# A change to a kernel

A Trainium2 kernel in raw Bass. Each change is traced through the code before it is run; then its result is given, and at the end why.

## The inputs

From the reference program:

~~~python
D_MODEL = 1024
BATCH = 1
SEQ = 1024
DEPTH = 1
D_MIX = D_MODEL
HEAD_DIM = 64
D_HYENA = D_MIX // 2
D_FOURIER = D_MIX - D_HYENA
N_HYENA_HEADS = D_HYENA // HEAD_DIM
N_FOURIER_GROUPS = D_FOURIER // HEAD_DIM
N_MIX_HEADS = N_HYENA_HEADS + N_FOURIER_GROUPS
D_IN_PROJ = 3 * D_HYENA + D_FOURIER
SHORT_CONV = 3
FILTER_EMB = 33
FILTER_BANDS = (FILTER_EMB - 1) // 2
FILTER_ORDER = 64
N_INNER_MLPS = 2
DECAY_FAST_PCT = 0.3
DECAY_SLOW_PCT = 1.5
DECAY_TARGET = 1e-2
N_GROUPS = 4
EXPERTS_PER_GROUP = 8
N_EXPERTS = N_GROUPS * EXPERTS_PER_GROUP
TOP_K = 2
D_EXPERT = D_MODEL // 2
MOE_BLOCK = 128
EPS = 1e-6
CHUNK = 64
BAND_CHUNKS = 9
ATTN_HEADS = 8
ATTN_WIDTH = ATTN_HEADS * HEAD_DIM
POOL_WINDOWS = (2, 4, 8, 16)
POOL_GROUPS = len(POOL_WINDOWS)
POOL_WIDTH = D_MODEL // 2
POOL_GROUP_DIM = POOL_WIDTH // POOL_GROUPS
MAX_REL_DIST = 256
N_REL = 2 * MAX_REL_DIST + 1
D_FF = 2816
CONV_WIDTH = 3
N_BRANCH = 2
_drawn_inputs = setup_inputs
def setup_inputs(seed=0):
    out = dict(first_inputs(seed))
    for name, value in second_inputs(seed + 1).items():
        if name != "x":
            out[name + "_2"] = value
    return out
def setup_inputs(seed=0):
    import zlib
    import numpy as np
    out = dict(_drawn_inputs(seed))
    spreads = {}
    factors = {'f_b_in': 3.695,
     'f_freq': 3.945,
     'b_group': 5.377,
     'b_router': 4.203,
     'b_gate_2': 8.0,
     'rel_bias_2': 6.346,
     'conv_b_2': 6.838}
    for name, (base, spread) in spreads.items():
        noise = np.random.default_rng([zlib.crc32(name.encode()), seed]).standard_normal(out[name].shape)
        drawn = base * np.exp(spread * noise) if base else spread * noise
        out[name] = jnp.asarray(drawn.astype(out[name].dtype))
    for name, factor in factors.items():
        out[name] = (out[name] * factor).astype(out[name].dtype)
    return out
~~~

## The kernel

This version passes the check below. Parts that the changes do not touch are left out, as marked.

~~~python
from contextlib import ExitStack, contextmanager
import numpy as np
import concourse.bass as bass
from concourse import mybir
ALU = mybir.AluOpType
ACT = mybir.ActivationFunctionType
AX_X = mybir.AxisListType.X
F32 = mybir.dt.float32
I32 = mybir.dt.int32
F32R = mybir.dt.float32r
P = 128
SEQ = 1024
D = 1024
TT = SEQ // P
KT = D // P
BANK = 512
EPS = 1e-6
D_HYENA = 512
HT = D_HYENA // P
HEAD = 64
F_EMB = 33
F_BANDS = (F_EMB - 1) // 2
F_ORDER = 64
HALF = SEQ // 2
JT = HALF // P
TWO_PI = 2.0 * np.pi
QUART = HALF // 2
# ... lines 28 to 31 left out
CAP = 88
OVER = 2 * SEQ // (CAP + 1)
FULL_BLOCKS = (SEQ + CAP - 1) // CAP
BLOCKS = EXPERTS + OVER
# ... lines 36 to 65 left out
FT = D_FF // P
# ... lines 67 to 72 left out
COLS = {}
# ... lines 74 to 77 left out
    COLS[_name] = (_at, _n)
    _at += _n
N_COLS = _at
def col(params, name, i, rows=P):
    at, n = COLS[name]
    assert 0 <= i < n
    return params[0:rows, at + i:at + i + 1]
class Steps:
    def __init__(self, sem):
        self.sem = sem
        self.n = 0
    def end(self, instruction):
        self.n += 1
        instruction.then_inc(self.sem, 1)
    def wait(self, engine):
        engine.wait_ge(self.sem, self.n)
# ... lines 94 to 99 left out
    for _ in range(n):
        nc.tensor.matmul(out, m.ident[:], m.ones[:], start=True, stop=True)
class SplitRing:
    def __init__(self, nc, m, mem, name, slots, shape, raw, raw_in=None):
# ... lines 104 to 111 left out
    def load(self, engine, s, use, source, first=False):
# ... lines 113 to 115 left out
    def high(self, act, s, use, first=False):
# ... lines 117 to 128 left out
class WideProduct:
    def __init__(self, nc, m, mem, name, xT, weight, raw, raw_in, ps):
        def sb(part, shape):
            return mem.enter_context(nc.sbuf_tensor(f"{name}_{part}", shape, F32R))
        self.nc, self.xT, self.weight, self.raw, self.ps = nc, xT, weight, raw, ps
# ... lines 134 to 145 left out
    def weight_high(self, act, k):
        act.wait_ge(self.raw_in[k % 2], 16 * (k // 2 + 1))
        self.nc.scalar.activation(self.w[0][:, k, :], self.raw[k % 2], ACT.Copy).then_inc(self.w_high, 1)
# ... lines 149 to 176 left out
    rows = A["half_tables"][n, a * 2 * P:(a + 1) * 2 * P, 0:QUART]
    return rows.rearrange("(p s) f -> p s f", s=2)
# ... lines 179 to 184 stand in the diff
        self.w_mid = mem.enter_context(nc.sbuf_tensor("f_w_mid", [P, 2, F_ORDER], F32))
        self.lag_sum, self.lag_dif = (m.K[:, trig].rearrange("p a j c -> p (a j) c") for trig in range(2))
        self.pos, self.arg, self.turns, self.hid_mid = (self.lag_dif[:, i, :] for i in range(4))
        self.decay = m.res[:, 4:8, :].rearrange("p t (h c) -> p (t h) c", h=2)
        self.table = m.res[:, 4:8, :].rearrange("p n (a s f) -> p n a s f", a=2, s=2)
# ... lines 190 to 194 left out
        self.tab_in = [m.sem(f"filter_table_in{i}") for i in range(4)]
# ... lines 196 to 199 left out
        self.taps_read = m.sem("taps_read")
        self.taps_set = m.sem("taps_set")
# ... lines 202 to 289 stand in the diff
    split = gamma is not None
    with ExitStack() as mem:
        def sb(part, shape, dt=F32):
            return mem.enter_context(nc.sbuf_tensor(f"{name}_{part}", shape, dt))
        def sem(part):
            return m.sem(f"{name}_{part}")
# ... lines 296 to 302 left out
        ps = mem.enter_context(nc.psum_tensor(f"{name}_ps", [P, 2, KT, P], F32))
# ... lines 304 to 319 left out
        block = mem.enter_context(nc.Block())
# ... lines 321 to 350 left out
        def _(pool):
            if split:
                for t in range(TT):
                    pool.wait_ge(high_done, t + 1)
                    here = slice(t * P, (t + 1) * P)
                    nc.gpsimd.tensor_tensor(hT[1][:, :, here], full[:, t % 2, :, :], hT[0][:, :, here].bitcast(F32),
                                            ALU.subtract).then_inc(out_done, 1)
# ... lines 358 to 394 left out
        def _(pe):
            for t in range(TT):
                pe.wait_ge(scaled_done, t + 1)
                if t >= 2:
                    pe.wait_ge(full_done if split else out_done, t - 1)
                for k in range(KT):
                    last = nc.tensor.transpose(ps[:, t % 2, k, :], scaled[:, t % 2, k * P:(k + 1) * P], m.ident[:])
                last.then_inc(turned, 1)
                if tile_use is not None and t in tile_groups:
                    for done in tile_groups[t]:
                        pe.wait_ge(out_done, done + 1)
                        tile_use(pe, done)
# ... lines 407 to 430 left out
def project_first(nc, m, A, hT, filt):
    with ExitStack() as mem:
        sem = m.sem
# ... lines 434 to 440 stand in the diff
        ps = mem.enter_context(nc.psum_tensor("proj_ps", [P, PAIRS, 2, BANK], F32))
        filter_ps = mem.enter_context(nc.psum_tensor("taps_ps", [P, 2, BANK], F32))
# ... lines 443 to 446 left out
        steps = Steps(sem("proj_steps"))
# ... lines 448 to 462 left out
        block = mem.enter_context(nc.Block())
# ... lines 464 to 466 left out
        def _(sp):
# ... lines 468 to 473 left out
            sp.dma_start(m.params[:], A["params"]).then_inc(params_in, 16)
# ... lines 475 to 500 left out
        def _(pe):
# ... lines 502 to 516 left out
            def mlp(layer):
# ... lines 518 to 521 left out
                for n in range(2):
                    at = n * F_ORDER
                    if layer == 0:
                        w, data = filt.w_in[at:at + F_EMB, :], filt.pos[at:at + F_EMB, :]
                    else:
                        w, data = filt.w_mid[at:at + F_ORDER, layer - 1, :], (filt.hid, filt.hid_mid)[layer - 1][at:at + F_ORDER, :]
# ... lines 528 to 550 left out
            for c in range(COUNT):
# ... lines 552 to 556 left out
                product_part(c, 1, range(KT)).then_inc(ring.used[c % S], 1)
                if MLP_AFTER <= c < MLP_AFTER + 3:
# ... lines 559 to 564 stand in the diff
                act.wait_ge(full_done, t + 1)
                nc.scalar.activation(hT[0][:, :, t * P:(t + 1) * P], full[:, t % 2, :, :], ACT.Copy).then_inc(high_done, 1)
# ... lines 567 to 581 left out
            for c in range(COUNT):
# ... lines 583 to 585 left out
                if c < 3 * HT:
                    if c >= 2 * HT + 2:
                        act.wait_ge(proj_out, c - 1)
                    nc.scalar.activation(tile_target(c).rearrange("p (h c) -> p h c", h=2), ps[:, c % PAIRS, :, :],
                                         ACT.Identity, bias=col(m.params, "conv_b", c),
                                         scale=col(m.params, "conv_w", 3 * HT + c)).then_inc(centre, 1)
# ... lines 592 to 621 left out
        def _(dve):
            def turn_out(t):
# ... lines 624 to 627 left out
                scale = m.params[:, at:at + KT].unsqueeze(2).to_broadcast([P, KT, P])
# ... lines 629 to 645 left out
            def lags(n):
# ... lines 647 to 655 left out
                if n == 0:
                    steps.end(nc.vector.memset(filt.taps[0:1, 0, 1, :], 0.0))
                    steps.wait(dve)
                nc.vector.tensor_tensor(filt.lag_sum[:, n, :], taps[:, 0, :], taps[:, 1, :], ALU.add).then_inc(filt.taps_set, 1)
                nc.vector.tensor_tensor(filt.lag_dif[:, n, :], taps[:, 0, :], taps[:, 1, :], ALU.subtract).then_inc(filt.lags_done, 1)
# ... lines 661 to 663 left out
            for t in range(TT):
                dve.wait_ge(rms_done, t + 1)
                nc.vector.reciprocal(rstd[:, t:t + 1], rms[:, t:t + 1]).then_inc(rstd_done, 1)
# ... lines 667 to 674 left out
            for c in range(COUNT):
# ... lines 676 to 679 left out
                if c >= 3 * HT:
                    if c == 3 * HT:
# ... lines 682 to 687 stand in the diff
                steps.end(nc.vector.scalar_tensor_tensor(out=into[:, 1:SEQ], in0=raw[:, 0:SEQ - 1],
                                                         scalar=col(m.params, "conv_w", c), in1=into[:, 1:SEQ],
                                                         op0=ALU.mult, op1=ALU.add))
                steps.wait(dve)
# ... lines 692 to 694 left out
                if c >= 2 * HT:
                    steps.end(last)
                    steps.wait(dve)
                    last = nc.vector.tensor_tensor(m.zT[:, c % HT, :], m.zT[:, c % HT, :], conv[:, c % 2, :], ALU.mult)
                last.then_inc(proj_out, 1)
                if MLP_AFTER <= c < MLP_AFTER + 3:
# ... lines 701 to 707 stand in the diff
        sem = m.sem
        SLOTS = 4
        pair = sb("pair", [P, 2 * P])
        znat = sb("znat", [P, 2 * JT, D_HYENA])
        U = sb("U", [P, 2, 2, JT, BANK])
        folded = sb("folded", [P, 2, HT, 2, QUART])
        chan = sb("chan", [P, 2, 2, HT, 2 * P])
        table = sb("mix_table", [P, SLOTS, HALF])
        mids = sb("mids", [P, 2, HT])
# ... lines 717 to 728 stand in the diff
        z_turned = sem("z_turned")
        z_kept = sem("z_kept")
        later_kept = sem("mix_later_kept")
        split_done = sem("mix_split_done")
        fold_done = sem("fold_done")
        chan_mm = sem("chan_mm")
        chan_kept = sem("chan_kept")
        mid_mm = sem("mid_mm")
        mid_kept = sem("mid_kept")
# ... lines 738 to 744 stand in the diff
        def table_tile(n):
            if n < DFT:
                g, a = n // 2, n % 2
                return quarter_rows(A, 2 * (g % 2) + g // 2, a)
            if n < BACK:
                par, a, trig = (n - DFT) // 4, (n - DFT) // 2 % 2, n % 2
                return A["dft_tables"][2 * par + trig, a * P:(a + 1) * P, :]
            f, par, trig = (n - BACK) // 4, (n - BACK) // 2 % 2, n % 2
            return A["back_tables"][par, trig, f * P:(f + 1) * P, :]
        def place(n):
            here = table[:, n % SLOTS, :]
# ... lines 756 to 763 stand in the diff
        def _(sp):
            for n in range(N_TILES):
                if n >= SLOTS:
                    sp.wait_ge(tab_used, n - SLOTS + 1)
                sp.dma_start(place(n), table_tile(n)).then_inc(tab_in[n % SLOTS], 16)
                if n >= BACK + 2:
                    if n == BACK + 2:
                        sp.wait_ge(v_done, 2)
                    load_w_out(sp, n - (BACK + 2))
                if n == 1:
                    sp.dma_start(pair[:], A["pair_table"].rearrange("p t c -> p (t c)")).then_inc(pair_in, 16)
            for k in range(N_TILES - (BACK + 2), KT):
                load_w_out(sp, k)
        @block.tensor
        def _(pe):
            def arrived(n):
                pe.wait_ge(tab_in[n % SLOTS], 16 * (n // SLOTS + 1))
            def channel_transform(par):
                pe.wait_ge(fold_done, par + 1)
                for a in range(2):
                    if par:
                        pe.wait_ge(chan_kept, a + 1)
                    for c in range(HT):
                        for trig in range(2):
                            at = (c % 2) * 2 * P + trig * P
                            last = nc.tensor.matmul(ps[:, 2 * a + c // 2, at:at + P],
# ... lines 790 to 795 stand in the diff
                for c in range(HT):
                    at = BANK * (n % 2) + residue(n)
# ... lines 798 to 800 left out
            pe.wait_ge(z_kept, 2 * JT)
            for g in range(4):
                if g >= 2:
                    pe.wait_ge(split_done, g - 1)
                for a in range(2):
                    n = 2 * g + a
                    arrived(n)
                    for phase in range(2):
                        for f in range(2):
                            at = phase * QUART + f * P
# ... lines 811 to 825 stand in the diff
                for a in range(2):
                    for trig in range(2):
                        n = DFT + (par * 2 + a) * 2 + trig
                        arrived(n)
                        for c in range(HT):
                            last = nc.tensor.matmul(ps[:, 4 * (1 - par) + c, :], chan[:, par, a, c, trig * P:(trig + 1) * P],
                                                    table[:, n % SLOTS, :], start=(a == 0 and trig == 0),
# ... lines 833 to 838 stand in the diff
                    for trig in range(2):
                        n = BACK + f * 4 + par * 2 + trig
                        arrived(n)
                        for phase in range(2):
                            for c in range(HT):
# ... lines 844 to 850 stand in the diff
        def _(act):
            def keep_chan(n):
                act.wait_ge(chan_mm, n + 1)
                par, a = n // 2, n % 2
                nc.scalar.activation(chan[:, par, a, :, :].rearrange("p (b c) n -> p b (c n)", b=2),
                                     ps[:, 2 * a:2 * a + 2, :], ACT.Copy).then_inc(chan_kept, 1)
            for n in range(2 * JT):
                act.wait_ge(z_turned, n + 1)
                nc.scalar.activation(znat[:, n, :], ps[:, n % 4, :], ACT.Copy).then_inc(z_kept, 1)
            for g in range(4):
                act.wait_ge(tab_used, 2 * g + 2)
                if g >= 2:
# ... lines 863 to 876 stand in the diff
                for i in range(2):
                    nc.scalar.activation(four_low[:, c, i:HALF:2], ps[:, 4 + c, i:HALF:2], ACT.Identity,
                                         bias=mids[:, i, c:c + 1]).then_inc(four_kept, 1)
            act.wait_ge(tab_used, DFT + 8)
            nc.scalar.activation(four_high, ps[:, 0:4, :], ACT.Copy).then_inc(four_kept, 1)
# ... lines 882 to 887 stand in the diff
                last = nc.gpsimd.tensor_tensor(folded[:, trig, :, 0, 1:QUART], given[:, :, 2:HALF:2],
                                               given[:, :, SEQ - 2:HALF:-2], op)
            last.then_inc(fold_done, 1)
            for trig, op in enumerate((ALU.add, ALU.subtract)):
                last = nc.gpsimd.tensor_tensor(folded[:, trig, :, 1, :], given[:, :, 1:HALF:2],
                                               given[:, :, SEQ - 1:HALF:-2], op)
# ... lines 894 to 906 stand in the diff
                par, trig = g // 2, g % 2
                dve.wait_ge(later_kept, g + 1)
# ... lines 909 to 911 left out
                if par:
                    nc.vector.tensor_tensor(into[:, 1 - trig, 2:4, :], here, other, ALU.subtract).then_inc(split_done, 1)
                else:
                    first, second = (other, here) if trig else (here, other)
                    nc.vector.tensor_tensor(into[:, trig, 2:4, :], first, second, ALU.subtract).then_inc(split_done, 1)
            dve.wait_ge(split_done, 4)
# ... lines 918 to 925 stand in the diff
                    last = nc.vector.tensor_tensor(terms[:, :, i, :], U[:, a, :, f, :], m.K[:, b, :, f, :], ALU.mult)
                steps.end(last)
                steps.wait(dve)
# ... lines 929 to 931 left out
                steps.wait(dve)
# ... lines 933 to 935 left out
                steps.wait(dve)
# ... lines 937 to 947 left out
            given = m.mixT[:, HT:2 * HT, :]
# ... lines 949 to 967 stand in the diff
            return mem.enter_context(nc.sbuf_tensor(name, shape, dt))
        sem = m.sem
# ... lines 970 to 1021 left out
        block = mem.enter_context(nc.Block())
# ... lines 1023 to 1039 left out
        def _(pool):
            for c in range(KT):
                if c >= 2:
                    pool.wait_ge(mean_mm[1], c - 1)
                nc.gpsimd.tensor_tensor(sq[:, 2 + c % 2, :], m.mixT[:, c, BANK:SEQ], m.mixT[:, c, BANK:SEQ], ALU.mult) \
                    .then_inc(squared[1], 1)
# ... lines 1046 to 1167 left out
        def _(dve):
# ... lines 1169 to 1193 left out
            def norm(t):
                dve.wait_ge(tile_rms, t + 1)
                nc.vector.reciprocal(norm_rstd[:, t:t + 1], rms[:, t:t + 1]).then_inc(tile_rstd, 1)
# ... lines 1197 to 1226 left out
def first_mixer(nc, m, A):
    m.w_out_in = [m.sem(f"w_out_in{k}") for k in range(KT)]
# ... lines 1229 to 1242 stand in the diff
        def sb(name, shape, dt=F32):
            return mem.enter_context(nc.sbuf_tensor(name, shape, dt))
        self.w = sb("router_w", [P, KT, NL])
        self.b = sb("router_b", [P, NL])
        self.before = sb("before", [P, P])
# ... lines 1248 to 1262 left out
class ExpertWeights:
# ... lines 1264 to 1290 left out
    def high(self, act, n):
# ... lines 1292 to 1296 left out
    def rest(self, dve, n):
# ... lines 1298 to 1303 left out
class Rows:
    SLOTS = 3
    def __init__(self, nc, m, mem):
        self.nc, self.m = nc, m
        self.data = mem.enter_context(nc.sbuf_tensor("rows", [CAP, self.SLOTS, D], F32))
# ... lines 1309 to 1315 left out
        def sb(name, shape, dt=F32):
            return mem.enter_context(nc.sbuf_tensor(name, shape, dt))
        sem = m.sem
        before, idx, limits, ps = router.before, router.idx, router.limits, router.ps
# ... lines 1320 to 1327 left out
        first = sb("first", [P, TT])
# ... lines 1329 to 1351 left out
        second = sb("second_slot", [CAP, BLOCKS])
# ... lines 1353 to 1363 left out
        steps = Steps(sem("route_steps"))
        block = mem.enter_context(nc.Block())
        @block.sync
        def _(sp):
            for n in range(RAW_SLOTS):
                weights.load(sp, n)
        @block.tensor
        def _(pe):
            pe.wait_ge(pairs_done, 1)
            nc.tensor.matmul(ps[:, 1, 0:(TT + 1) * EXPERTS], m.ones[:], earlier[:].rearrange("p t e -> p (t e)"),
                             start=True, stop=False)
            last = nc.tensor.matmul(ps[:, 1, 0:TT * EXPERTS], before[:], both[:].rearrange("p t e -> p (t e)"),
                                    start=False, stop=True)
            last.then_inc(rank_mm, 1)
            pe.wait_ge(places_done, 1)
            for slot in range(2):
                for t in range(TT):
                    last = nc.tensor.matmul(ps[0:CAP, 0, 0:BLOCKS], at_row[:, slot, t, :], in_block[:, slot, t, :],
                                            start=(slot == 0 and t == 0), stop=(slot == 1 and t == TT - 1))
            last.then_inc(list_mm, 1)
        @block.gpsimd
        def _(pool):
            nc.gpsimd.memset(rows.data[:], 0.0).then_inc(rows.blank, 1)
            pool.wait_ge(rows.blank, 1)
            pool.wait_ge(ids_done, 1)
            for b in range(rows.SLOTS):
                rows.take(pool, b, m.row_ids[:, b:b + 1])
        @block.scalar
        def _(act):
            act.wait_ge(gdiff_done, 1)
            nc.scalar.activation(gexp[:], gdiff[:], ACT.Exp).then_inc(gexp_done, 1)
            act.wait_ge(diff_done, 1)
            nc.scalar.activation(ratio[:], diff[:], ACT.Exp).then_inc(ratio_done, 1)
            for n in range(SPLIT_SLOTS - 1):
                weights.high(act, n)
# ... lines 1399 to 1506 left out
        def sb(name, shape, dt=F32):
            return mem.enter_context(nc.sbuf_tensor(name, shape, dt))
        sem = m.sem
        S = 2
# ... lines 1511 to 1541 left out
        block = mem.enter_context(nc.Block())
# ... lines 1543 to 1820 left out
        def sb(name, shape, dt=F32):
            return mem.enter_context(nc.sbuf_tensor(name, shape, dt))
        sem = m.sem
# ... lines 1824 to 1836 left out
        steps = Steps(sem("combine_steps"))
        block = mem.enter_context(nc.Block())
        @block.sync
        def _(sp):
            count = sp.value_load(m.over_table[0:1, OVER:OVER + 1], min_val=0, max_val=OVER)
            sp.wait_ge(m.y_out[1], 16 * (EXPERTS // 2))
            sp.wait_ge(m.y_out[0], (count + EXPERTS // 2) * 16)
            sp.sem_inc(waited_rows, 1)
            for t in range(TT):
                if t == 1:
                    sp.dma_start(g_row[:], A["final_g"].to_broadcast([P, D])).then_inc(g_in, 16)
                if t >= BUF:
                    sp.wait_ge(summed, t - BUF + 1)
                for slot in range(2):
                    at = slot * SEQ + t * P
                    sp.dma_start(y[:, t % BUF, slot, :], m.y_dram[at:at + P, :]).then_inc(y_in[t % BUF], 16)
        @block.scalar
        def _(act):
            for t in range(TT):
                act.wait_ge(summed, t + 1)
                if t:
                    act.wait_ge(squared, t)
                nc.scalar.activation(squares[:], m.res[:, t, :], ACT.Square, accum_out=sums[:, t:t + 1]) \
                    .then_inc(squared, 1)
                act.wait_ge(squared, t + 1)
                nc.scalar.activation(rms[:, t:t + 1], sums[:, t:t + 1], ACT.Sqrt, bias=m.eps[:], scale=1.0 / D) \
                    .then_inc(rms_done, 1)
# ... lines 1864 to 1905 left out
        sem = m.sem
        S = 2
# ... lines 1908 to 1918 left out
        ps = mem.enter_context(nc.psum_tensor("qkvu_ps", [P, 4, 2, BANK], F32))
# ... lines 1920 to 1925 left out
        block = mem.enter_context(nc.Block())
# ... lines 1927 to 2076 left out
        def sb(name, shape, dt=F32):
            return mem.enter_context(nc.sbuf_tensor(name, shape, dt))
        sem = m.sem
# ... lines 2080 to 2089 left out
        scale = sb("inv_across", [P, 2, P])
# ... lines 2091 to 2104 left out
        block = mem.enter_context(nc.Block())
# ... lines 2106 to 2108 left out
        def _(sp):
            for s in range(2):
                at = (4 * ATT // P + s * KT) * P
                sp.dma_start(m.gates_raw[s], A["w_in_2"][0].rearrange("(k p) n -> p k n", p=P)[:, :, at:at + P]) \
                    .then_inc(m.gates_in[s], 16)
# ... lines 2114 to 2190 left out
        def _(pool):
            for n in range(N):
                pool.wait_ge(inv_done, n + 1)
                if n >= 2:
                    pool.wait_ge(pv_mm, n - 1)
                for h in range(2):
                    last = nc.gpsimd.tensor_scalar(spread[:, n % 2, h, :], m.ones[:, 0:HEAD], inv[:, n, h:h + 1], None, ALU.mult)
                last.then_inc(spread_done, 1)
# ... lines 2199 to 2228 left out
        def sb(name, shape, dt=F32):
            return mem.enter_context(nc.sbuf_tensor(name, shape, dt))
        sem = m.sem
        S = 2
# ... lines 2233 to 2242 left out
        data = (m.attT, m.poolT)
# ... lines 2244 to 2256 left out
        block = mem.enter_context(nc.Block())
# ... lines 2258 to 2375 left out
        def sb(part, shape):
            return mem.enter_context(nc.sbuf_tensor(f"{name}_{part}", shape, F32))
# ... lines 2378 to 2415 left out
        sem = m.sem
        norm = PostNorm(nc, m, mem, "mix_post", m.res)
        ps = mem.enter_context(nc.psum_tensor("w_o_ps", [P, 2, 2, BANK], F32))
# ... lines 2419 to 2430 left out
        block = mem.enter_context(nc.Block())
# ... lines 2432 to 2542 left out
        if given in (self.T1, self.T2, self.T3):
# ... lines 2544 to 2569 left out
def ffn_up(nc, m, A, blocks, up, pieces):
    with ExitStack() as mem:
        def sb(name, shape, dt=F32):
            return mem.enter_context(nc.sbuf_tensor(name, shape, dt))
        sem = m.sem
        H = KT // 2
        SLOTS = 10
        AHEAD = 8
        flat = m.res[:].rearrange("p t d -> p (t d)")
# ... lines 2579 to 2587 left out
        ps = mem.enter_context(nc.psum_tensor("up_ps", [P, 8, BANK], F32))
# ... lines 2589 to 2600 left out
        block = mem.enter_context(nc.Block())
# ... lines 2602 to 2606 left out
        GIVEN = {"P1": TokenBlocks.B11, "P2": TokenBlocks.B21, "P3": TokenBlocks.B22, "P4": TokenBlocks.T4,
# ... lines 2608 to 2778 left out
class DownPieces:
    SLOTS = 3
# ... lines 2781 to 2790 left out
def ffn_down(nc, m, A, pieces):
    with ExitStack() as mem:
        sem = m.sem
        S = pieces.SLOTS
        QUAD = 4
        N = 2 * FT
        res = mem.enter_context(nc.sbuf_tensor("final_res", [P, TT, D], F32))
# ... lines 2798 to 2802 left out
        ps = mem.enter_context(nc.psum_tensor("down_ps", [P, QUAD, 2, BANK], F32))
# ... lines 2804 to 2807 left out
        block = mem.enter_context(nc.Block())
        @block.sync
        def _(sp):
            for n in range(S, N):
                sp.wait_ge(x_rest_done, n - S + 1)
                sp.wait_ge(ring.rest_done[n % S], n // S)
                pieces.load(sp, n)
                if n == S:
                    sp.dma_start(norm.gamma[:], A["norm_ffn_post_2"].to_broadcast([P, D])).then_inc(norm.gamma_in, 16)
                    sp.dma_start(res[:], m.res_dram.rearrange("(t p) d -> p t d", p=P)).then_inc(norm.res_in, 16)
            for t in range(TT):
                sp.wait_ge(norm.added, t + 1)
                sp.dma_start(A["out"][0, t * P:(t + 1) * P, :], res[:, t, :]).then_inc(stored, 16)
            sp.wait_ge(stored, 16 * TT)
# ... lines 2822 to 2888 left out
def second_block(nc, m, A):
# ... lines 2890 to 2893 left out
    with ExitStack() as mem:
        m.mix_at = nc.sbuf_base + -nc.sbuf_base % 32
        m.mixT = mem.enter_context(nc.sbuf_tensor("mixT2", [P, KT, SEQ], F32))
        with ExitStack() as mem2:
            def sb(name, shape, dt=F32):
                return mem2.enter_context(nc.sbuf_tensor(name, shape, dt))
# ... lines 2900 to 2905 left out
            with nc.sbuf_tensor("v", [P, TT, ATT], F32) as m.v:
# ... lines 2907 to 2940 left out
class Shared:
    def __init__(self, nc, ctx):
        def sb(name, shape, dt=F32):
            return ctx.enter_context(nc.sbuf_tensor(name, shape, dt))
        self.sem = nc.alloc_semaphore
        self.params = sb("params", [P, N_COLS])
# ... lines 2947 to 2952 stand in the diff
        self.eps_set = self.sem("eps_set")
# ... lines 2954 to 2960 left out
        def sem(name):
            made.append(nc.alloc_semaphore(name))
            return made[-1]
        self.sem = sem
        yield
        self.sem = whole
        nc.clear_and_free_semaphores(made)
        nc.all_engine_barrier()
def _tables():
# ... lines 2970 to 2973 left out
    trig = np.stack([np.cos(angle[:HALF]), np.cos(angle[HALF:]), np.sin(angle[:HALF]), np.sin(angle[HALF:])])
    back = trig.reshape(2, 2, HALF, HALF).transpose(1, 0, 3, 2) / SEQ
    whole = 2 * np.pi / SEQ * np.outer(split, np.arange(HALF, dtype=np.float64))
    scale = 1.0 / np.sqrt(SEQ * HEAD)
# ... lines 2978 to 2995 left out
    before = np.triu(np.ones((P, P)), 1)
# ... lines 2997 to 3031 left out
    arrays, A = {}, {}
    for name, a in _laid_out(inputs).items():
        arrays[f"in_{name}_dram"] = a
        A[name] = nc.dram_tensor(f"in_{name}_dram", a.shape, mybir.dt.from_np(a.dtype), kind="ExternalInput").ap()
# ... lines 3036 to 3039 left out
~~~

## The check

Each version is built for the chip and then run in the instruction-level simulator with its race detector on. The run must end, and the outputs must be finite and agree with the reference within bounds. A version can fail by a data race, a semaphore race, a deadlock, NaN or inf, wrong values, a read of memory that it has not written, or a refusal by the build. The simulator fills memory that was never written with NaN and refuses most reads of bytes that still belong to an earlier tile.

## Change 1, to the kernel above

~~~diff
--- before.py
+++ after.py
@@ -179,6 +179,7 @@
 class Filter:
     def __init__(self, nc, m, mem):
         assert 2 * F_ORDER == P
+        self.size = mem.enter_context(nc.sbuf_tensor("filter_size", [P, D_HYENA], F32))
         self.w_out = mem.enter_context(nc.sbuf_tensor("f_w_out", [P, 2 * D_HYENA], F32))
         self.hid = mem.enter_context(nc.sbuf_tensor("filter_hid", [P, BANK], F32))
         self.w_in = mem.enter_context(nc.sbuf_tensor("f_w_in", [P, F_ORDER], F32))
@@ -202,88 +203,7 @@
         self.lags_done = m.sem("lags_done")
         self.abs_done = m.sem("abs_done")
         self.size_step = m.sem("size_step")
-def filter_spectrum(nc, m, A, filt):
-    with ExitStack() as mem:
-        def sb(name, shape, dt=F32):
-            return mem.enter_context(nc.sbuf_tensor(name, shape, dt))
-        sem = m.sem
-        lag_sum, lag_dif, table, tab_in = filt.lag_sum, filt.lag_dif, filt.table, filt.tab_in
-        lag_neg = sb("lag_neg", [P, 2, 2, D_HYENA])
-        later = sb("filter_later", [P, 2, BANK])
-        even_part = sb("even_part", [P, JT, BANK])
-        ps = mem.enter_context(nc.psum_tensor("filter_ps", [P, 8, BANK], F32))
-        spec_mm = sem("spec_mm")
-        norm_mm = sem("norm_mm")
-        norm_done = sem("norm_done")
-        neg_done = sem("lag_neg_done")
-        later_kept = sem("filter_later_kept")
-        even_done = sem("filter_even_done")
-        spec_done = sem("spec_done")
-        block = mem.enter_context(nc.Block())
-        @block.tensor
-        def _(pe):
-            def even(trig):
-                pe.wait_ge(tab_in[2 * trig], 32)
-                data = lag_dif if trig else lag_sum
-                for a in range(2):
-                    for phase in range(2):
-                        for f in range(2):
-                            last = nc.tensor.matmul(ps[:, 2 * phase + f, :], table[:, 2 * trig, a, phase, f * P:(f + 1) * P],
-                                                    data[:, 2 * phase + a, :], start=(a == 0), stop=(a == 1))
-                last.then_inc(spec_mm, 1)
-            def odd(trig):
-                data = lag_dif if trig else lag_sum
-                for mirror in range(2):
-                    turn = trig ^ mirror
-                    pe.wait_ge(tab_in[2 * turn + 1], 32)
-                    for a in range(2):
-                        for phase in range(2):
-                            given = lag_neg[:, trig, a, :] if mirror and phase else data[:, JT + 2 * phase + a, :]
-                            for f in range(2):
-                                last = nc.tensor.matmul(ps[:, 4 + 2 * mirror + f, :],
-                                                        table[:, 2 * turn + 1, a, phase, f * P:(f + 1) * P], given,
-                                                        start=(a == 0 and phase == 0), stop=(a == 1 and phase == 1))
-                last.then_inc(spec_mm, 1)
-            pe.wait_ge(filt.lags_done, 2 * JT)
-            even(0)
-            pe.wait_ge(filt.size_step, 2 * 2 * JT + 1)
-            for c in range(HT):
-                last = nc.tensor.matmul(ps[:, 6, c:c + 1], filt.size[:, c * P:(c + 1) * P], m.ones[:, 0:1],
-                                        start=True, stop=True)
-            last.then_inc(norm_mm, 1)
-            pe.wait_ge(norm_done, 1)
-            pe.wait_ge(neg_done, 2)
-            odd(0)
-            pe.wait_ge(even_done, 1)
-            even(1)
-            pe.wait_ge(spec_done, 1)
-            odd(1)
-        @block.scalar
-        def _(act):
-            for trig, data in enumerate((lag_sum, lag_dif)):
-                nc.scalar.activation(lag_neg[:, trig, :, :], data[:, 2 * JT - 2:2 * JT, :], ACT.Copy, scale=-1.0) \
-                    .then_inc(neg_done, 1)
-            for trig in range(2):
-                act.wait_ge(spec_mm, 2 * trig + 1)
-                if trig:
-                    act.wait_ge(even_done, 1)
-                nc.scalar.activation(later[:], ps[:, 2:4, :], ACT.Copy).then_inc(later_kept, 1)
-        @block.vector
-        def _(dve):
-            dve.wait_ge(norm_mm, 1)
-            nc.vector.reciprocal(m.inv_size[:], ps[:, 6, 0:HT]).then_inc(norm_done, 1)
-            for trig in range(2):
-                dve.wait_ge(later_kept, trig + 1)
-                if trig:
-                    dve.wait_ge(spec_done, 1)
-                nc.vector.tensor_tensor(even_part[:, 0:2, :], ps[:, 0:2, :], later[:], ALU.add)
-                first, second = (later[:], ps[:, 0:2, :]) if trig else (ps[:, 0:2, :], later[:])
-                nc.vector.tensor_tensor(even_part[:, 2:4, :], first, second, ALU.subtract).then_inc(even_done, 1)
-                dve.wait_ge(even_done, trig + 1)
-                dve.wait_ge(spec_mm, 2 * trig + 2)
-                nc.vector.tensor_tensor(m.K[:, trig, 0, :, :], even_part[:], ps[:, 4:8, :], ALU.add)
-                nc.vector.tensor_tensor(m.K[:, trig, 1, :, :], even_part[:], ps[:, 4:8, :], ALU.subtract) \
-                    .then_inc(spec_done, 1)
+        self.size_mm = m.sem("filter_size_mm")
 def norm_to_T(nc, m, name, hT, gamma=None, gamma_row=None, rows_out=None, x_ready=None, res_out=None,
               loads_before=None, loads_after=None, tile_use=None,
               scratch=None, next_ring=None):
@@ -434,7 +354,7 @@
         S = 2
         PAIRS = 3
         COUNT = 4 * HT
-        MLP_AFTER, TAPS_AFTER = 1, 4
+        MLP_AFTER, TAPS_AFTER, SIZE_AFTER = 1, 4, 13
         conv = m.res[:, S:S + 2, :]
         ring = SplitRing(nc, m, mem, "proj_w", S, [KT, P], [m.res[:, s, :].rearrange("p (k c) -> p k c", k=KT) for s in range(S)])
         weights = A["w_in"][0].rearrange("(k p) n -> p k n", p=P)
@@ -559,6 +479,12 @@
                     mlp(c - MLP_AFTER)
                 if TAPS_AFTER <= c < TAPS_AFTER + 2 * JT:
                     taps(c - TAPS_AFTER)
+                if c == SIZE_AFTER:
+                    pe.wait_ge(filt.size_step, 2 * 2 * JT + 1)
+                    for n in range(HT):
+                        last = nc.tensor.matmul(filter_ps[:, 0, n:n + 1], filt.size[:, n * P:(n + 1) * P], m.ones[:, 0:1],
+                                                start=True, stop=True)
+                    last.then_inc(filt.size_mm, 1)
         @block.scalar
         def _(act):
             def leave(t):
@@ -682,6 +608,11 @@
                         dve.wait_ge(filt.lags_done, 2 * JT)
                         dve.wait_ge(filt.size_step, 2 * 2 * JT + 1)
                     nc.vector.tensor_copy(m.mixT[:, c - 2 * HT, :], raw).then_inc(proj_out, 1)
+                    if c == SIZE_AFTER + 1:
+                        dve.wait_ge(filt.size_mm, 1)
+                        at, n = COLS["f_bias"]
+                        nc.vector.reciprocal(m.inv_size[:], filter_ps[:, 0, 0:HT])
+                        nc.vector.tensor_tensor(m.bias_size[:], filter_ps[:, 0, 0:HT], m.params[:, at:at + n], ALU.mult)
                     continue
                 into = tile_target(c)
                 dve.wait_ge(centre, c + 1)
@@ -701,7 +632,7 @@
                     mlp_argument(c - MLP_AFTER)
                 if TAPS_AFTER <= c < TAPS_AFTER + 2 * JT:
                     lags(c - TAPS_AFTER)
-def transform_mixes(nc, m, A):
+def transform_mixes(nc, m, A, filt):
     with ExitStack() as mem:
         def sb(name, shape, dt=F32):
             return mem.enter_context(nc.sbuf_tensor(name, shape, dt))
@@ -717,12 +648,22 @@
         ps = mem.enter_context(nc.psum_tensor("mix_ps", [P, 8, BANK], F32))
         flat = m.res[:].rearrange("p t d -> p (t d)")
         even_part = flat[:, 0:4 * SEQ].rearrange("p (g f c) -> p g f c", g=2, c=BANK)
-        odd_part = flat[:, 4 * SEQ:8 * SEQ].rearrange("p (g f c) -> p g f c", g=2, c=BANK)
+        odd_part = folded[:].rearrange("p a h q n -> p a (h q n)").rearrange("p g (f c) -> p g f c", c=BANK)
         V = flat.rearrange("p (g r f c) -> p g r f c", g=2, r=4, c=BANK)
         w_out_raw = m.K[:].rearrange("p a b f c -> p (a b f c)").rearrange("p (n c) -> p n c", c=SEQ)
         later = chan[:, 1, :, :, :].rearrange("p a h n -> p a (h n)").rearrange("p a (b n) -> p a b n", b=2)
         four_low = folded[:, 0, :, :, :].rearrange("p h q n -> p h (q n)")
         four_high = folded[:, 1, :, :, :].rearrange("p h q n -> p h (q n)")
+        lag_sum, lag_dif, spec_table = filt.lag_sum, filt.lag_dif, filt.table
+        lag_neg = chan[:, 0, :, :, :].rearrange("p a h n -> p a (h n)").rearrange("p a (b n) -> p a b n", b=2)
+        spec_even = chan[:, 1, :, :, :].rearrange("p a h n -> p a (h n)").rearrange("p a (b n) -> p (a b) n", b=2)
+        spec_later = znat[:, 0:2, :]
+        spec_mm = sem("spec_mm")
+        neg_done = sem("lag_neg_done")
+        spec_later_kept = sem("spec_later_kept")
+        spec_even_done = sem("spec_even_done")
+        spec_done = sem("spec_done")
+        U_done = sem("mix_U_done")
         pair_in = sem("pair_in")
         tab_in = [sem(f"mix_table_in{i}") for i in range(SLOTS)]
         tab_used = sem("mix_table_used")
@@ -738,7 +679,6 @@
         v_done = sem("v_done")
         four_kept = sem("four_kept")
         bias_done = sem("bias_done")
-        z_done = sem("z_done")
         steps = Steps(sem("mix_steps"))
         DFT, BACK, N_TILES = 2 * JT, 4 * JT, 6 * JT
         block = mem.enter_context(nc.Block())
@@ -756,8 +696,6 @@
             return here.rearrange("p (s f) -> p s f", s=2) if n < DFT else here
         def load_w_out(sp, k):
             sp.dma_start(w_out_raw[:, k, :], A["w_out"][0, k * P:(k + 1) * P, :]).then_inc(m.w_out_in[k], 16)
-        def gated_by_pool(n):
-            return n < 2 * HT - 1 and n % 2 == 0
         def of_parity(data, c, par):
             return data[:, c, :].rearrange("p (i s q) -> p q s i", s=2, q=2)[:, par]
         @block.sync
@@ -790,6 +728,28 @@
                                                     folded[:, trig, c, par, a * P:(a + 1) * P],
                                                     pair[:, trig * P:(trig + 1) * P], start=True, stop=True)
                     last.then_inc(chan_mm, 1)
+            def even(trig):
+                pe.wait_ge(filt.tab_in[2 * trig], 32)
+                data = lag_dif if trig else lag_sum
+                for a in range(2):
+                    for phase in range(2):
+                        for f in range(2):
+                            last = nc.tensor.matmul(ps[:, 2 * phase + f, :], spec_table[:, 2 * trig, a, phase, f * P:(f + 1) * P],
+                                                    data[:, 2 * phase + a, :], start=(a == 0), stop=(a == 1))
+                last.then_inc(spec_mm, 1)
+            def odd(trig):
+                data = lag_dif if trig else lag_sum
+                for mirror in range(2):
+                    turn = trig ^ mirror
+                    pe.wait_ge(filt.tab_in[2 * turn + 1], 32)
+                    for a in range(2):
+                        for phase in range(2):
+                            given = lag_neg[:, trig, a, :] if mirror and phase else data[:, JT + 2 * phase + a, :]
+                            for f in range(2):
+                                last = nc.tensor.matmul(ps[:, 4 + 2 * mirror + f, :],
+                                                        spec_table[:, 2 * turn + 1, a, phase, f * P:(f + 1) * P], given,
+                                                        start=(a == 0 and phase == 0), stop=(a == 1 and phase == 1))
+                last.then_inc(spec_mm, 1)
             for n in range(2 * JT):
                 if n >= 4:
                     pe.wait_ge(z_kept, n - 3)
@@ -811,15 +771,25 @@
                             last = nc.tensor.matmul(ps[:, 4 * (g % 2) + 2 * phase + f, :], table[:, n % SLOTS, at:at + P],
                                                     znat[:, JT * (g // 2) + 2 * phase + a, :], start=(a == 0), stop=(a == 1))
                     last.then_inc(tab_used, 1)
+            pe.wait_ge(filt.lags_done, 2 * JT)
+            pe.wait_ge(split_done, 3)
+            even(0)
+            pe.wait_ge(split_done, 4)
+            pe.wait_ge(neg_done, 2)
+            odd(0)
+            pe.wait_ge(spec_even_done, 1)
+            even(1)
+            pe.wait_ge(spec_done, 1)
+            odd(1)
             pe.wait_ge(pair_in, 16)
-            pe.wait_ge(split_done, 3)
+            pe.wait_ge(spec_even_done, 2)
             channel_transform(0)
-            pe.wait_ge(split_done, 4)
+            channel_transform(1)
+            pe.wait_ge(spec_done, 2)
             for c in range(HT):
                 last = nc.tensor.matmul(ps[:, 4, c:c + 1], pair[:, 0:P], m.mixT[:, HT + c, HALF:HALF + 1],
                                         start=True, stop=True)
             last.then_inc(mid_mm, 1)
-            channel_transform(1)
             pe.wait_ge(mid_kept, 2)
             for par in range(2):
                 pe.wait_ge(chan_kept, 2 * par + 2)
@@ -833,6 +803,11 @@
                                                     stop=(a == 1 and trig == 1))
                         last.then_inc(tab_used, 1)
             pe.wait_ge(four_kept, 2 * HT + 1)
+            pe.wait_ge(bias_done, HT)
+            for c in range(HT):
+                for par in range(2):
+                    nc.tensor.matmul(ps[:, 2 * c + par, :].rearrange("p (s i) -> p s i", s=2), m.ident[:], of_parity(m.zT, c, par),
+                                     start=True, stop=False)
             for f in range(2):
                 pe.wait_ge(v_done, f + 1)
                 for par in range(2):
@@ -844,7 +819,7 @@
                                 last = nc.tensor.matmul(ps[:, 2 * c + par, phase * QUART:(phase + 1) * QUART],
                                                         V[:, trig, par + 2 * phase, f, c * P:(c + 1) * P],
                                                         table[:, n % SLOTS, phase:HALF:2],
-                                                        start=(f == 0 and trig == 0 and phase == 0),
+                                                        start=False,
                                                         stop=(f == 1 and trig == 1 and phase == 1))
                         last.then_inc(tab_used, 1)
         @block.scalar
@@ -863,14 +838,21 @@
                     act.wait_ge(split_done, g - 1)
                 at = 4 * (g % 2) + 2
                 nc.scalar.activation(later[:, g % 2], ps[:, at:at + 2, :], ACT.Copy).then_inc(later_kept, 1)
-            keep_chan(0)
-            keep_chan(1)
+            act.wait_ge(filt.lags_done, 2 * JT)
+            for trig, data in enumerate((lag_sum, lag_dif)):
+                nc.scalar.activation(lag_neg[:, trig, :, :], data[:, 2 * JT - 2:2 * JT, :], ACT.Copy, scale=-1.0) \
+                    .then_inc(neg_done, 1)
+            for trig in range(2):
+                act.wait_ge(spec_mm, 2 * trig + 1)
+                if trig:
+                    act.wait_ge(spec_even_done, 1)
+                nc.scalar.activation(spec_later, ps[:, 2:4, :], ACT.Copy).then_inc(spec_later_kept, 1)
+            act.wait_ge(spec_mm, 4)
+            for n in range(4):
+                keep_chan(n)
             act.wait_ge(mid_mm, 1)
             for i in range(2):
                 nc.scalar.activation(mids[:, i, :], ps[:, 4, 0:HT], ACT.Copy, scale=float((1 - 2 * i) / np.sqrt(SEQ * HEAD))).then_inc(mid_kept, 1)
-            act.wait_ge(split_done, 4)
-            keep_chan(2)
-            keep_chan(3)
             act.wait_ge(mid_kept, 2)
             act.wait_ge(tab_used, DFT + 4)
             for c in range(HT):
@@ -882,6 +864,7 @@
         @block.gpsimd
         def _(pool):
             given = m.mixT[:, HT:2 * HT, :]
+            pool.wait_ge(U_done, 1)
             nc.gpsimd.tensor_copy(folded[:, 0, :, 0, 0:1], given[:, :, 0:1])
             nc.gpsimd.memset(folded[:, 1, :, 0, 0:1], 0.0)
             for trig, op in enumerate((ALU.add, ALU.subtract)):
@@ -894,13 +877,8 @@
             last.then_inc(fold_done, 1)
             pool.wait_ge(z_turned, 2 * JT)
             for c in range(HT):
-                nc.gpsimd.tensor_scalar(m.zT[:, c, :], m.zT[:, c, :], col(m.params, "f_bias", c), None, ALU.mult) \
+                nc.gpsimd.tensor_scalar(m.zT[:, c, :], m.zT[:, c, :], m.bias_size[:, c:c + 1], None, ALU.mult) \
                     .then_inc(bias_done, 1)
-            for n in range(2 * HT):
-                if gated_by_pool(n):
-                    pool.wait_ge(z_done, n + 1)
-                    x0 = of_parity(m.mixT, n % HT, n // HT)
-                    nc.gpsimd.tensor_tensor(x0, x0, of_parity(m.zT, n % HT, n // HT), ALU.mult)
         @block.vector
         def _(dve):
             for g in range(4):
@@ -918,8 +896,20 @@
             for trig in range(2):
                 nc.vector.tensor_tensor(U[:, trig, 0, :, :], even_part[:, trig], odd_part[:, trig], ALU.add)
                 last = nc.vector.tensor_tensor(U[:, trig, 1, :, :], even_part[:, trig], odd_part[:, trig], ALU.subtract)
-            steps.end(last)
-            steps.wait(dve)
+            last.then_inc(U_done, 1)
+            dve.wait_ge(U_done, 1)
+            for trig in range(2):
+                dve.wait_ge(spec_later_kept, trig + 1)
+                if trig:
+                    dve.wait_ge(spec_done, 1)
+                nc.vector.tensor_tensor(spec_even[:, 0:2, :], ps[:, 0:2, :], spec_later, ALU.add)
+                first, second = (spec_later, ps[:, 0:2, :]) if trig else (ps[:, 0:2, :], spec_later)
+                nc.vector.tensor_tensor(spec_even[:, 2:4, :], first, second, ALU.subtract).then_inc(spec_even_done, 1)
+                dve.wait_ge(spec_even_done, trig + 1)
+                dve.wait_ge(spec_mm, 2 * trig + 2)
+                nc.vector.tensor_tensor(m.K[:, trig, 0, :, :], spec_even, ps[:, 4:8, :], ALU.add)
+                nc.vector.tensor_tensor(m.K[:, trig, 1, :, :], spec_even, ps[:, 4:8, :], ALU.subtract).then_inc(spec_done, 1)
+            dve.wait_ge(spec_done, 2)
             terms = znat[:].rearrange("p (q i) c -> p q i c", q=2)
             def filtered(f):
                 for i, (a, b) in enumerate(((0, 0), (1, 1), (0, 1), (1, 0))):
@@ -949,19 +939,13 @@
             dve.wait_ge(four_kept, 2 * HT + 1)
             nc.vector.tensor_tensor(given[:, :, 0:HALF], four_low, four_high, ALU.add)
             nc.vector.tensor_tensor(given[:, :, HALF:SEQ], four_low, four_high, ALU.subtract)
-            dve.wait_ge(bias_done, HT)
             for par in range(2):
                 dve.wait_ge(tab_used, BACK + 4 + 2 * (par + 1))
                 for c in range(HT):
-                    n = par * HT + c
-                    z = of_parity(m.zT, c, par)
+                    x0 = of_parity(m.mixT, c, par)
                     nc.vector.scalar_tensor_tensor(
-                        out=z, in0=ps[:, 2 * c + par, :].rearrange("p (s i) -> p s i", s=2), scalar=m.inv_size[:, c:c + 1],
-                        in1=z, op0=ALU.mult, op1=ALU.add).then_inc(z_done, 1)
-                    if not gated_by_pool(n):
-                        dve.wait_ge(z_done, n + 1)
-                        x0 = of_parity(m.mixT, c, par)
-                        nc.vector.tensor_tensor(x0, x0, z, ALU.mult)
+                        out=x0, in0=ps[:, 2 * c + par, :].rearrange("p (s i) -> p s i", s=2), scalar=m.inv_size[:, c:c + 1],
+                        in1=x0, op0=ALU.mult, op1=ALU.mult)
 def head_norm_route(nc, m, A):
     with ExitStack() as mem:
         def sb(name, shape, dt=F32):
@@ -1229,14 +1213,11 @@
     with nc.sbuf_tensor("K", [P, 2, 2, JT, BANK], F32) as m.K:
         with nc.sbuf_tensor("mixT", [P, KT, SEQ], F32) as m.mixT:
             with nc.sbuf_tensor("zT", [P, HT, SEQ], F32) as m.zT:
-                with nc.sbuf_tensor("filter_size", [P, D_HYENA], F32) as size:
-                    with nc.sbuf_tensor("hT1_high", [P, KT, SEQ], F32R) as high, \
-                            nc.sbuf_tensor("hT1_rest", [P, KT, SEQ], F32R) as rest, ExitStack() as mem:
-                        filt = Filter(nc, m, mem)
-                        filt.size = size
-                        project_first(nc, m, A, (high, rest), filt)
-                    filter_spectrum(nc, m, A, filt)
-                transform_mixes(nc, m, A)
+                with nc.sbuf_tensor("hT1_high", [P, KT, SEQ], F32R) as high, \
+                        nc.sbuf_tensor("hT1_rest", [P, KT, SEQ], F32R) as rest, ExitStack() as mem:
+                    filt = Filter(nc, m, mem)
+                    project_first(nc, m, A, (high, rest), filt)
+                transform_mixes(nc, m, A, filt)
             head_norm_route(nc, m, A)
 class Router:
     def __init__(self, nc, m, mem):
@@ -2947,6 +2928,7 @@
         self.ident = sb("ident", [P, P])
         self.ones = sb("ones", [P, P])
         self.inv_size = sb("inv_size", [P, HT])
+        self.bias_size = sb("bias_size", [P, HT])
         self.eps = sb("eps", [P, 1])
         self.res_at = nc.sbuf_base + -nc.sbuf_base % 32
         self.res = sb("res", [P, TT, D])
~~~

### Trace

1. The hunks, in order.
- `Filter` now allocates `filter_size` [P, 512] and makes the semaphore `filter_size_mm`. `filter_spectrum` is removed.
- `project_first`: `SIZE_AFTER = 13`. PE writes `filter_ps[:, 0, 0:4]` at c = 13. DVE computes `m.inv_size` and `m.bias_size` at c = 14.
- `transform_mixes` takes `filt`. `odd_part` moves into `folded`, `lag_neg` into `chan[:, 0]`, `spec_even` into `chan[:, 1]`, and `spec_later` into `znat[:, 0:2]`. Six semaphores are added, and `z_done` and `gated_by_pool` go.
- PE: `even` and `odd` run before both channel transforms, the mid matmuls follow, and identity matmuls seed the eight banks.
- ACT: makes `lag_neg` and `spec_later`, then runs all four `keep_chan` calls together.
- Pool: waits for `U_done`, scales by `bias_size`, and loses its gating loop.
- DVE: builds the spectrum after U, and the final gate is one instruction.
- `first_mixer` drops a nesting level. `Shared` gains `bias_size` [P, 4].

2. Is the size matmul safe in `filter_ps` bank 0? `taps` runs for c = 4..11, so no tap matmul follows c = 11. PE waits `filt.size_step` >= 17, and DVE waits for the same value at c = 12, so the count is reachable. `proj_ps` takes 3*2 = 6 banks and `taps_ps` 2, so banks are disjoint. DVE at c = 14 waits `size_mm` >= 1; PE issued that increment at c = 13, before product 14. Each DVE instruction has one PSUM input. `f_bias` was indexed with c < HT in Pool's scaling before the change; its width n is in a left-out line. `inv_size` and `bias_size` are next read in a later block. Nothing fails here on the printed lines.

3. Does anything freed get read in `transform_mixes`? `lag_sum` and `lag_dif` are `m.K[:, 0]` and `m.K[:, 1]`, and `table` is `m.res[:, 4:8]`; both owners are still open. `filt.size` is consumed in `project_first`. The first writer of res[:, 4:8] here is now V, because `odd_part` left it. V is written after `dve.wait_ge(spec_done, 2)`, which follows `spec_mm` 4, the last table read. That closes.

4. `odd_part`: `folded` is [P, 2, 4, 2, 256], so each g has 2048 floats, viewed as 4 x 512. DVE writes and reads it, then `last.then_inc(U_done, 1)`. Pool's first write to `folded` comes after `pool.wait_ge(U_done, 1)`. Ordered.

5. PSUM in the spectrum. `even(0)` writes banks 0..3 after `split_done` 3, which covers g = 2, whose banks are 0..3. `odd(0)` writes 4..7 after `split_done` 4. `even(1)` waits for `spec_even_done` 1; DVE has read banks 0:2 by then and had waited for ACT's read of 2:4. `odd(1)` waits for `spec_done` 1. `channel_transform(0)` writes banks `2 * a + c // 2` = 0..3 after `spec_even_done` 2, while DVE may still read 4..7, which are different banks. The mid matmul in bank 4 waits for `spec_done` 2. No bank conflict.

6. K overwritten in place: DVE writes `m.K[:, 0]` after `spec_mm` 2, when `even(0)` and `odd(0)` are complete. ACT's two reads for `lag_neg` are before `neg_done` 2, which PE awaited before `odd(0)`. For trig = 1 the writes follow `spec_mm` 4. Closed.

7. `lag_neg` in `chan[:, 0]`: ACT overwrites it in `keep_chan(0)` and `keep_chan(1)` (par = 0). PE's last read is in `odd(1)`, and `act.wait_ge(spec_mm, 4)` covers it. `spec_later` in `znat` is first written after `spec_mm` 1, behind all PE reads of `znat`; its second write waits for `spec_even_done` 1. Both are ordered.

8. `chan[:, 1]` now has three tenants. `later` is read by DVE up to `split_done` 4, and `spec_even` is written by DVE afterwards. Is `spec_even` dead when the channel data arrives? In the trig = 1 trip, DVE waits `spec_mm` 4, then reads `spec_even` twice, for `m.K[:, 1, 0]` and `m.K[:, 1, 1]`; only the second signals, raising `spec_done` to 2.
 ACT's `keep_chan(2)` has n = 2, par = 1, a = 0, and writes `chan[:, 1, 0]`, which is exactly `spec_even[:, 0:2, :]`. `keep_chan(3)` writes `spec_even[:, 2:4, :]`. The ACT waits before it are `spec_mm` 4 and `chan_mm` 3.

9. Does `chan_mm` 3 imply `spec_done` 2 through PE? PE order is: `odd(1)`; `pair_in` 16; `spec_even_done` 2; `channel_transform(0)` (`chan_mm` 1, 2); `channel_transform(1)` (`chan_mm` 3, 4); only then `pe.wait_ge(spec_done, 2)`. Inside `channel_transform(1)` the waits are `fold_done` 2 and `chan_kept` 1, then 2. `chan_kept` comes from ACT's own first two copies. `fold_done` comes from Pool, whose added wait is `U_done` 1, raised before the spectrum starts. `spec_even_done` 2 marks the write of `spec_even`, not its later reads. The removed `act.wait_ge(split_done, 4)` would not cover these reads either. No path reaches `spec_done` 2.
 The two DVE reads and the ACT writes of `keep_chan(2)` and `keep_chan(3)` are therefore unordered.

10. Would the timing hide it? Each fp32 DVE instruction covers 2048 elements, about 2.3 us by the Trainium skill's VectorE page for `tensor_tensor`, so the pair takes over 4 us after `spec_mm` 4. PE needs 16 + 8 small fp32 matmuls and an ACT copy in that window. The values may well come out right, yet no semaphore carries the order. The Trainium skill's overview says engines run in parallel and are synchronised only through semaphores.

11. The identity seed: PE waits `four_kept` 9 and `bias_done` 4. `of_parity` gives [P, 2, 256], 512 columns, one bank for each `2 * c + par`. `start=True` clears and writes the full bank, and the later `start=False` matmuls add to the set bits. The algebra is inv_size * (size * bias * z + conv) * x0, which matches the former result. The last gate has one PSUM input and works in place on x0, ordered by `tab_used`.

12. Cycles: PE needs `spec_even_done` and `spec_done` from DVE, DVE needs `spec_later_kept` from ACT, and ACT needs `spec_mm` from PE, each issued earlier on its queue. Pool needs only `U_done`. There is no cycle.

13. Weighing: space, banks, values and progress hold on the printed lines. The one fault is ACT overwriting `chan[:, 1]` in `keep_chan(2)` and `keep_chan(3)` without an order against DVE's last reads of `spec_even`. A race detector that follows semaphores should report it whatever the timing. The forecast is a data race.

Verdict before the run: it fails with a data race (chance of passing: 8 in 100).

### Result

The version failed with a data race.

~~~text
RaceCondition: Single-core race (core 0)
WRITE(chan) without proper synchronization with prior op READ(chan) which is DVE instruction #138, but this WRITE is only synchronized with DVE instructions through #136.
Prior Instruction I-2014 : DVE TensorTensor out=[dt.float32@K_set+6144:[[8192, 128], [1, 2048]]] in=[dt.float32@chan_set+2048:[[4096, 128], [1, 2048]], dt.float32@mix_ps_set+2048:[[4096, 128], [1, 2048]]] op=AluOpType.subtract  update:S[spec_done]++1
Current Instruction I-1948 : ACT Activation wait:S[chan_mm]>=3 out=[dt.float32@chan_set+2048:[[4096, 128], [1, 1024]]] in=[dt.float32@mix_ps_set:[[4096, 128], [1, 1024]], 0, 1, 0] func=ActivationFunctionType.Copy  update:S[chan_kept]++1
~~~

## Trying a fix

Step 9 found it. ACT I-1948 is `keep_chan(2)` (`chan_mm` >= 3), writing `chan` from 2048 for 1024 floats; I-2014, DVE #138, is the second trig = 1 K write. ACT is covered through #136 only. `keep_chan(2)` needs `spec_done` 2, which also orders `keep_chan(3)`.

~~~diff
--- before.py
+++ after.py
@@ -850,4 +850,6 @@
             act.wait_ge(spec_mm, 4)
             for n in range(4):
+                if n == 2:
+                    act.wait_ge(spec_done, 2)
                 keep_chan(n)
             act.wait_ge(mid_mm, 1)
~~~

The second `spec_done` increment is on DVE's last read of `spec_even`, so the wait orders both copies into `chan[:, 1]`. DVE reaches it from `spec_mm` 4 and ACT's second `spec_later_kept`, both earlier than the new wait, so no cycle arises. No space or count changes. The remaining risk is a fault this race hid in the untested inverse transform, seed or final gate; these look ordered on the printed lines. Chance of passing: 89 in 100.

The patched version passed the check.

The run confirms that `act.wait_ge(spec_done, 2)` removes the reported race and completes with correct values in the simulator; the patched version was not run on a chip. It cures the fault. The only overlap it gives up is the unsafe one: `keep_chan(0)` and `keep_chan(1)` may still run beside DVE's last reads. Waiting for `spec_done` 2 on PE before `channel_transform(1)` would also order the copies, but would hold PE's matmuls too.

## Why change 1 failed

The deciding rule is in the Trainium skill's overview: engines are ordered only through semaphores. By that rule a chip has a real hazard: an early ACT write would put channel values into `m.K`. Whether timing would expose it is not run.

In the passing kernel the spectrum's `even_part` was a buffer of its own in `filter_spectrum`, a function that ended before `transform_mixes` allocated `chan`. No channel copy ran in the block that read it.

The trace in hindsight. The forecast was right, and steps 8 and 9 decided it. Two side remarks are false, though neither touches the verdict. Step 9 says `U_done` is raised before the spectrum starts, but PE's `even(0)` waits only for `split_done` 3 and the filter's own semaphores, so it can start earlier. DVE's share of the spectrum follows `U_done`, and so does PE's `even(1)`, through `spec_even_done` 1; PE's `even(0)` and `odd(0)` do not wait for it. Step 12 says Pool needs only `U_done`, but Pool also waits for `z_turned` at `2 * JT` before it scales `m.zT`. Step 2 left the width of `f_bias` to a left-out line, and step 10's guess that values "may well come out right" is not run. The pass of the patched version shows, in the simulator, no fault in the width of `f_bias`, in `filter_ps`, in `odd_part`, in the seeded banks, in the final gate or in the waits.

To carry over. When a scratch buffer is moved onto bytes that another engine later fills, follow the new writer's waits back to the last read of the scratch; a semaphore raised at its write does not cover the reads after it.
